# Half tiles of the expert stage transposed inside their own group, and a half tile allowed in the first group

A Trainium2 kernel in raw Bass, reviewed for correctness before it was run.

## The reference

~~~python
import jax, jax.numpy as jnp
from jax import lax
import numpy as np
D_MODEL = 1024
BATCH = 1
SEQ = 2048
DEPTH = 1
MIX_WIDTH = D_MODEL
GLA_HEADS = 4
GLA_DV = (MIX_WIDTH // 2) // GLA_HEADS
GLA_DK = GLA_DV // 2
GLA_GATE_RANK = 16
GLA_GATE_NORM = 16.0
GLA_CHUNK = 16
RET_HEADS = 4
RET_DK = (MIX_WIDTH // 2) // RET_HEADS
RET_DV = RET_DK
RET_CHUNK = 128
ROPE_BASE = 10000.0
N_EXPERTS = 32
TOP_K = 4
D_EXPERT = D_MODEL
SWIGLU_LIMIT = 7.0
SWIGLU_ALPHA = 1.702
EPS = 1e-6
GLA_QK = GLA_HEADS * GLA_DK
GLA_VW = GLA_HEADS * GLA_DV
RET_QK = RET_HEADS * RET_DK
RET_VW = RET_HEADS * RET_DV
MIX_IN = 2 * GLA_QK + 2 * GLA_VW + GLA_GATE_RANK + 2 * RET_QK + 2 * RET_VW
kernel_name = 'hymba_gla_retnet_moe_adaln'
def rmsnorm(x, w):
    xf = x.astype(jnp.float32)
    y = xf * lax.rsqrt(jnp.mean(xf * xf, axis=-1, keepdims=True) + EPS)
    return (y * w.astype(jnp.float32)).astype(x.dtype)
def layernorm_nobias(x, w):
    xf = x.astype(jnp.float32)
    mu = jnp.mean(xf, axis=-1, keepdims=True)
    var = jnp.mean(jnp.square(xf - mu), axis=-1, keepdims=True)
    return ((xf - mu) * lax.rsqrt(var + EPS) * w.astype(jnp.float32))
def rotary(x, positions):
    half = x.shape[-1] // 2
    inv = ROPE_BASE ** (-jnp.arange(half, dtype=jnp.float32) / half)
    ang = positions.astype(jnp.float32)[..., None] * inv
    cos = jnp.cos(ang)[:, :, None, :]
    sin = jnp.sin(ang)[:, :, None, :]
    x1, x2 = x[..., :half].astype(jnp.float32), x[..., half:].astype(jnp.float32)
    return jnp.concatenate([x1 * cos - x2 * sin, x1 * sin + x2 * cos], axis=-1).astype(x.dtype)
def chunk_state_scan(decay, U):
    def step(S, inp):
        d, u = inp
        return d * S + u, S
    _, prev = lax.scan(step, jnp.zeros_like(U[0]), (decay, U))
    return prev
def gla_chunked(q, k, v, log_a):
    B, S, H, dk = q.shape
    dv = v.shape[-1]
    C = GLA_CHUNK
    N = S // C
    q = q.reshape(B, N, C, H, dk)
    k = k.reshape(B, N, C, H, dk)
    v = v.reshape(B, N, C, H, dv)
    b = jnp.cumsum(log_a.astype(jnp.float32).reshape(B, N, C, H, dk), axis=2)
    causal = jnp.tril(jnp.ones((C, C), dtype=bool))[:, :, None, None]
    diff = b[:, :, :, None] - b[:, :, None, :]
    decay = jnp.exp(jnp.where(causal, diff, -jnp.inf))
    A = jnp.einsum('bntshd,bnshd->bnhts', decay * q[:, :, :, None], k)
    o_intra = jnp.einsum('bnhts,bnshv->bnthv', A, v)
    b_last = b[:, :, -1]
    k_up = k * jnp.exp(b_last[:, :, None] - b)
    U = jnp.einsum('bnshd,bnshv->nbhdv', k_up, v).astype(jnp.float32)
    chunk_decay = jnp.exp(b_last).transpose(1, 0, 2, 3)[..., None]
    S_prev = chunk_state_scan(chunk_decay, U)
    o_inter = jnp.einsum('bnthd,nbhdv->bnthv', q * jnp.exp(b), S_prev)
    return (o_intra + o_inter).reshape(B, S, H, dv)
def retention_chunked(q, k, v, log_gamma):
    B, S, H, dk = q.shape
    dv = v.shape[-1]
    C = RET_CHUNK
    N = S // C
    q = q.reshape(B, N, C, H, dk)
    k = k.reshape(B, N, C, H, dk)
    v = v.reshape(B, N, C, H, dv)
    idx = jnp.arange(C, dtype=jnp.float32)
    rel = idx[:, None] - idx[None, :]
    Dmask = jnp.where((rel >= 0)[None], jnp.exp(rel[None] * log_gamma[:, None, None]), 0.0)
    scores = jnp.einsum('bnthd,bnshd->bnhts', q, k) * Dmask
    o_intra = jnp.einsum('bnhts,bnshv->bnthv', scores, v)
    xi = jnp.exp((idx + 1.0)[:, None] * log_gamma[None, :])
    zeta = jnp.exp((C - 1.0 - idx)[:, None] * log_gamma[None, :])
    U = jnp.einsum('bnshd,bnshv->nbhdv', k * zeta[None, None, :, :, None], v).astype(jnp.float32)
    chunk_decay = jnp.broadcast_to(jnp.exp(C * log_gamma)[None, None, :, None, None], (N, 1, H, 1, 1))
    R_prev = chunk_state_scan(chunk_decay, U)
    o_inter = jnp.einsum('bnthd,nbhdv->bnthv', q * xi[None, None, :, :, None], R_prev)
    return (o_intra + o_inter).reshape(B, S, H, dv)
def hybrid_mixer(h, positions, w_in, w_gk2, b_gk, gla_onorm, ret_onorm, w_out):
    B, S, _ = h.shape
    sizes = [GLA_QK, GLA_QK, GLA_VW, GLA_VW, GLA_GATE_RANK, RET_QK, RET_QK, RET_VW, RET_VW]
    cuts = np.cumsum(sizes)[:-1].tolist()
    proj = h @ w_in
    gq, gk, gv, gg, glr, rq, rk, rv, rg = jnp.split(proj, cuts, axis=-1)
    gq = gq.reshape(B, S, GLA_HEADS, GLA_DK) * (GLA_DK ** -0.5)
    gk = gk.reshape(B, S, GLA_HEADS, GLA_DK)
    gv = gv.reshape(B, S, GLA_HEADS, GLA_DV)
    log_a = jax.nn.log_sigmoid((glr @ w_gk2 + b_gk).astype(jnp.float32)) / GLA_GATE_NORM
    log_a = log_a.reshape(B, S, GLA_HEADS, GLA_DK)
    o_gla = gla_chunked(gq, gk, gv, log_a)
    o_gla = rmsnorm(o_gla.astype(jnp.float32), gla_onorm) * jax.nn.silu(gg.reshape(B, S, GLA_HEADS, GLA_DV).astype(jnp.float32))
    log_gamma = jnp.log(1.0 - jnp.exp2(-5.0 - jnp.arange(RET_HEADS, dtype=jnp.float32)))
    rq = rotary(rq.reshape(B, S, RET_HEADS, RET_DK), positions)
    rk = rotary(rk.reshape(B, S, RET_HEADS, RET_DK), positions) * (RET_DK ** -0.5)
    rv = rv.reshape(B, S, RET_HEADS, RET_DV)
    o_ret = retention_chunked(rq, rk, rv, log_gamma)
    o_ret = layernorm_nobias(o_ret, ret_onorm) * jax.nn.silu(rg.reshape(B, S, RET_HEADS, RET_DV).astype(jnp.float32))
    o = jnp.concatenate([o_gla.reshape(B, S, GLA_VW), o_ret.reshape(B, S, RET_VW)], axis=-1).astype(h.dtype)
    return o @ w_out
def moe_ffn(h, w_router, b_router, w_gu, b_gu, w_down, b_down):
    B, S, D = h.shape
    T = B * S
    hf = h.reshape(T, D)
    logits = (hf @ w_router + b_router).astype(jnp.float32)
    top_val, top_idx = lax.top_k(logits, TOP_K)
    weights = jax.nn.softmax(top_val, axis=-1).astype(h.dtype)
    flat_e = top_idx.reshape(-1)
    order = jnp.argsort(flat_e)
    sorted_e = flat_e[order]
    tok = order // TOP_K
    group_sizes = jnp.bincount(flat_e, length=N_EXPERTS).astype(jnp.int32)
    xs = hf[tok]
    gu = lax.ragged_dot(xs, w_gu, group_sizes) + b_gu[sorted_e]
    gate, up = jnp.split(gu, 2, axis=-1)
    gate = jnp.minimum(gate, SWIGLU_LIMIT)
    up = jnp.clip(up, -SWIGLU_LIMIT, SWIGLU_LIMIT)
    act = (up + 1.0) * (gate * jax.nn.sigmoid(SWIGLU_ALPHA * gate))
    out = lax.ragged_dot(act.astype(h.dtype), w_down, group_sizes) + b_down[sorted_e]
    out = out * weights.reshape(-1)[order][:, None]
    y = jnp.zeros((T, D), dtype=out.dtype).at[tok].add(out)
    return y.reshape(B, S, D).astype(h.dtype)
def setup_inputs(seed: int = 0) -> dict:
    key = jax.random.key(seed)
    ks = jax.random.split(key, 24)
    f32 = jnp.float32
    L, D, E, F = DEPTH, D_MODEL, N_EXPERTS, D_EXPERT
    nrm = lambda k, shape, fan: jax.random.normal(k, shape, f32) * (fan ** -0.5)
    x = jax.random.normal(ks[0], (BATCH, SEQ, D), f32)
    c = jax.random.normal(ks[1], (BATCH, D), f32)
    positions = (jnp.arange(SEQ, dtype=jnp.int32)[None, :]
                 + jax.random.randint(ks[2], (BATCH, 1), 0, 1024, dtype=jnp.int32))
    return {
        'x': x,
        'c': c,
        'positions': positions,
        'w_ada': nrm(ks[3], (L, D, 6 * D), D),
        'b_ada': 0.02 * jax.random.normal(ks[4], (L, 6 * D), f32),
        'norm1': 1.0 + 0.05 * jax.random.normal(ks[5], (L, D), f32),
        'w_in': nrm(ks[6], (L, D, MIX_IN), D),
        'w_gk2': nrm(ks[7], (L, GLA_GATE_RANK, GLA_QK), GLA_GATE_RANK),
        'b_gk': 0.1 * jax.random.normal(ks[8], (L, GLA_QK), f32),
        'gla_onorm': 1.0 + 0.05 * jax.random.normal(ks[9], (L, GLA_DV), f32),
        'ret_onorm': 1.0 + 0.05 * jax.random.normal(ks[10], (L, RET_DV), f32),
        'w_out': nrm(ks[11], (L, MIX_WIDTH, D), MIX_WIDTH),
        'norm2': 1.0 + 0.05 * jax.random.normal(ks[12], (L, D), f32),
        'w_router': nrm(ks[13], (L, D, E), D),
        'b_router': 0.01 * jax.random.normal(ks[14], (L, E), f32),
        'w_gu': nrm(ks[15], (L, E, D, 2 * F), D),
        'b_gu': 0.02 * jax.random.normal(ks[16], (L, E, 2 * F), f32),
        'w_down': nrm(ks[17], (L, E, F, D), F),
        'b_down': 0.02 * jax.random.normal(ks[18], (L, E, D), f32),
        'norm_f': 1.0 + 0.05 * jax.random.normal(ks[19], (D,), f32),
    }
def reference(x, c, positions, w_ada, b_ada, norm1, w_in, w_gk2, b_gk, gla_onorm, ret_onorm,
              w_out, norm2, w_router, b_router, w_gu, b_gu, w_down, b_down, norm_f):
    for l in range(DEPTH):
        mod = jax.nn.silu(c) @ w_ada[l] + b_ada[l]
        sh1, sc1, g1, sh2, sc2, g2 = jnp.split(mod[:, None, :], 6, axis=-1)
        h = rmsnorm(x, norm1[l]) * (1.0 + sc1) + sh1
        x = x + g1 * hybrid_mixer(h, positions, w_in[l], w_gk2[l], b_gk[l],
                                  gla_onorm[l], ret_onorm[l], w_out[l])
        h = rmsnorm(x, norm2[l]) * (1.0 + sc2) + sh2
        x = x + g2 * moe_ffn(h, w_router[l], b_router[l], w_gu[l], b_gu[l], w_down[l], b_down[l])
    return rmsnorm(x, norm_f)
_drawn_inputs = setup_inputs
def setup_inputs(seed=0):
    import zlib
    import numpy as np
    out = dict(_drawn_inputs(seed))
    spreads = {}
    factors = {'b_router': 2.673, 'b_gu': 6.905, 'b_down': 8.0}
    for name, (base, spread) in spreads.items():
        noise = np.random.default_rng([zlib.crc32(name.encode()), seed]).standard_normal(out[name].shape)
        drawn = base * np.exp(spread * noise) if base else spread * noise
        out[name] = __import__('jax').numpy.asarray(drawn.astype(out[name].dtype))
    for name, factor in factors.items():
        out[name] = (out[name] * factor).astype(out[name].dtype)
    return out
~~~

## The kernel before

This version passed the check below.

Parts that the change does not touch are left out, as marked.

~~~python
from contextlib import ExitStack
import numpy as np
import concourse.bass as bass
from concourse import mybir
P = 128
F32 = mybir.dt.float32
F32R = mybir.dt.float32r
I32 = mybir.dt.int32
ALU = mybir.AluOpType
ACT = mybir.ActivationFunctionType
AX_X = mybir.AxisListType.X
D = 1024
S = 2048
NT = S // P
KD = D // P
N = 512
EPS = 1e-6
GH, GDK, GDV, RANK = 4, 64, 128, 16
RH, RDK = 4, 128
GATE_NORM = 16.0
SUB = 32
ROPE_BASE = 10000.0
PROJ = 3584
NC_IN = PROJ // N
GLR = 1536
C_GQ, C_GK, C_GV, C_GG = 0, 256, 512, 1024
C_RQ, C_RK, C_RV, C_RG = 1536, 2048, 2560, 3072
E = 32
TOPK = 4
GT = 3
HALF, HR = GT, P // 2
SLOTS = GT + 1
HALF_BIT = 4
ROWS = S + P
PLACES = E * NT
NG = (S * TOPK - E) // (GT * P) + E
PIECES = 4
SK = KD // PIECES
RAW = 2 * PIECES
FIELDS = 7
LIMIT = 7.0
SIG = 1.702
def w_in_column(chunk):
    return chunk * N + (RANK if chunk * N >= GLR else 0)
class Kit:
    def __init__(self, nc, ctx, phase):
        self.nc, self.ctx, self.phase, self.signals = nc, ctx, phase, []
    def sb(self, name, shape, dt=F32):
        return self.ctx.enter_context(self.nc.sbuf_tensor(f"{self.phase}_{name}", shape, dt))
    def ps(self, name, shape):
        return self.ctx.enter_context(self.nc.psum_tensor(f"{self.phase}_bank_{name}", shape, F32))
    def sem(self, name):
        self.signals.append(self.nc.alloc_semaphore(f"{self.phase}_{name}"))
# ... lines 54 to 129 left out
CONST_AT = constants()[1]
CONST_SHARED = CONST_AT["inv_freq"][0]
GAMMA_TILE = [float(np.exp(P * np.log(1.0 - 2.0 ** (-5.0 - h)))) for h in range(RH)]
def phase_modulation(nc, k, A, keep):
    FIRST = 4
    HK = KD // 2
# ... lines 136 to 143 left out
    HALF = RDK // 2
# ... lines 145 to 151 left out
    TWO_PI = 2 * np.pi
# ... lines 153 to 155 left out
    MAGIC = 12582912.0
# ... lines 157 to 274 left out
def phase_projection(nc, k, A, keep):
    HT = NT // 2
    CHUNKS, QUARTERS = 2 * NC_IN, 4
    QROWS = KD // QUARTERS
# ... lines 279 to 292 left out
    MODS, PIECES = 4, 2
# ... lines 294 to 299 left out
    C_SILU, C_Q, C_K, C_V = (C_GG // N, C_RG // N), C_RQ // N, C_RK // N, C_RV // N
    C_POST = (C_Q, C_K, C_V)
# ... lines 302 to 589 left out
def phase_mixer(nc, k, A, keep):
    FROM = CONST_AT["sum_to"][0]
    own_const = k.sb("const", [P, sum(w for _, w in CONST_AT.values()) - FROM])
    PAIR = GH // 2
    NSUB = P // SUB
    kcols = [SUB * (i + 1) for i in range(NSUB)]
    kfrom = [sum(kcols[:i]) for i in range(NSUB)]
    KW = sum(kcols)
    MOST_EXP = float(np.exp(80.0))
    GV, GG, RK, RV, RG = (n * N for n in range(5))
# ... lines 600 to 617 left out
    R = k.sb("ret_state", [P, RH, RDK])
# ... lines 619 to 638 left out
    with nc.Block() as block:
# ... lines 640 to 696 left out
        def _(pool):
            nc.gpsimd.memset(St[:], 0.0).then_inc(pool_set, 1)
            nc.gpsimd.memset(R[:], 0.0).then_inc(pool_set, 1)
            nc.gpsimd.memset(sg[:], 0.0).then_inc(pool_set, 1)
            nc.gpsimd.memset(qt[:], 0.0).then_inc(pool_set, 1)
            for n in names:
                pool.sem_inc(ev[n], 2)
            def low_rank(t):
                pool.wait_ge(ev["z"], t + 2)
                nc.gpsimd.tensor_copy(glr[:], glr_t[:, bass.ds(t * P, P)]).then_inc(ev["glr"], 1)
            def k_up(t, u, j):
                pool.wait_ge(early_in[u], (j + 1) * 32)
# ... lines 709 to 712 left out
            def gate_weights(u, j):
# ... lines 714 to 716 left out
                c = j >> 2 if isinstance(j, int) else (j >> 2).with_bounds(min_val=0, max_val=1)
                nc.gpsimd.tensor_tensor(at, at, g1[:, bass.ds(c, 1)], ALU.mult).then_inc(w_gated, 1)
            def step(i, u, j):
                if has(i, 1):
# ... lines 721 to 732 left out
        def _(act):
# ... lines 734 to 742 left out
            def sums(t):
                act.wait_ge(ev["run"], t + 3)
                act.wait_ge(ev["exps"], t + 2)
                act.wait_ge(ev["d"], t + 2)
# ... lines 747 to 810 left out
        def _(dve):
# ... lines 812 to 815 left out
            def log_decay(t):
                dve.wait_ge(ev["ln"], t + 3)
                dve.wait_ge(ev["run"], t + 2)
                nc.vector.scalar_tensor_tensor(out=la[:], in0=b_z[:, 0:2 * P], scalar=0.0, in1=az_l[:],
                                               op0=ALU.min, op1=ALU.subtract).then_inc(ev["la"], 1)
# ... lines 821 to 918 left out
        def _(pe):
# ... lines 920 to 926 left out
            def running_sums(t):
# ... lines 928 to 931 left out
                nc.tensor.matmul(b_run[:, 2 * P:4 * P], const("sum_after"), la[:], start=True,
                                 stop=True).then_inc(ev["run"], 1)
            def gla_turn(t, u, j):
                pe.wait_ge(early_in[u], (j + 1) * 32)
# ... lines 936 to 1003 left out
def routing_programs(nc, k, A, keep):
# ... lines 1005 to 1052 left out
    NOWHERE = 3.0e38
    def sync(sp):
        def load_o(i, u):
            sp.wait_ge(ev["t1"], i + 1)
            sp.dma_start(o[:, u], o_t[:, bass.ds(i + 1, 1)]).then_inc(o_in[u], 16)
        def load_x(i, u):
            sp.wait_ge(ev["x2"], i + 1)
            sp.dma_start(x[:, u], x_t[:, bass.ds(i, 1)]).then_inc(x_in[u], 16)
        for u in range(2):
            load_o(u, u)
# ... lines 1063 to 1071 left out
        def store_y(t, u):
            sp.wait_ge(ev["yi"], t + 3)
            sp.sem_inc(wait_carrier, 1)
            for half in range(2):
                sp.dma_start(y_t[half][:, bass.ds(t, 1)], yi[:, u, half * N:(half + 1) * N]).then_inc(y_out[u], 16)
        for u in range(2):
            sp.sem_inc(y_out[u], 32)
# ... lines 1079 to 1091 left out
        sp.sem_inc(rows_left, 1)
    def gpsimd(pool):
        nc.gpsimd.memset(run[:], 0.0).then_inc(pool_set, 1)
        for n in names:
            pool.sem_inc(ev[n], 2)
# ... lines 1097 to 1100 left out
        with pool.Fori(0, NT // 2) as j:
            for u in range(2):
                i = j * 2 + u
                pool.wait_ge(ev["rec"], i + 3)
                pool.sem_inc(wait_carrier, 1)
                for c in range(TOPK):
                    pool.indirect_dma_start(out=keep["places"],
                                            out_offset=bass.IndirectOffsetOnAxis(ap=idx[:, u, c:c + 1], axis=0),
                                            in_=rec[:, u, c], in_offset=None).then_inc(place_out, 16)
                pool.wait_ge(place_out, (i + 1) * 16 * TOPK)
                pool.sem_inc(ev["stored"], 1)
        pool.sem_inc(rows_left, 1)
    def scalar(act):
# ... lines 1114 to 1127 left out
        def step(i, u, j):
# ... lines 1129 to 1141 left out
            act.wait_ge(ev["h2"], now)
            act.dma_start(h2_t[:, bass.ds(i, 1)], h2[:]).then_inc(h2_out, 16)
            act.wait_ge(ev["t2"], now)
            act.wait_ge(ev["lg"], last)
# ... lines 1146 to 1162 left out
    def vector(dve):
# ... lines 1164 to 1167 left out
        SETUP, BEFORE, PER = own.n + 1, 15, 25
# ... lines 1169 to 1196 left out
        def list_places(t, u):
# ... lines 1198 to 1215 left out
            own(nc.vector.tensor_copy(rec[:, u, :, 0], const("token")[:, bass.ds(t, 1)].to_broadcast([P, TOPK])))
            nc.vector.tensor_copy(rec[:].bitcast(F32)[:, u, :, 1], wj[:]).then_inc(ev["rec"], 1)
        def step(i, u, j):
            now, last = i + 3, i + 2
# ... lines 1220 to 1241 left out
            own(nc.vector.max(best[:], lg[:]))
            nc.vector.tensor_scalar(neg[:], best[:, 0:1], -1.0, None, ALU.mult).then_inc(ev["lgs"], 1)
            own(nc.vector.memset(best[:, TOPK:8], NOWHERE))
            dve.sem_inc(wait_carrier, 1)
# ... lines 1246 to 1260 left out
        residual(0, 0, 0, 0)
        for_tiles(dve, step)
        own.base, own.n = SETUP + NT * PER - BEFORE, 0
        list_places(NT - 1, 1)
        first_rows(NT - 1, 1, NT // 2 - 1)
        dve.sem_inc(rows_left, 1)
        fin = Steps(dve, k.sem("fin"))
        def over_from(name):
            fin(nc.vector.tensor_tensor(over[:], run[:].unsqueeze(2).to_broadcast([P, E, NT]),
                                        const(name).unsqueeze(1).to_broadcast([P, E, NT]), ALU.is_gt))
        over_from("tile_from")
        fin(nc.vector.tensor_reduce(tiles[:], over[:], AX_X, ALU.add))
        fin(nc.vector.tensor_scalar(run[:, 0:1], run[:, 0:1], float(HR), None, ALU.add))
        fin(nc.vector.tensor_scalar(tiles[:, 0:1], tiles[:, 0:1], 1.0, None, ALU.max))
        over_from("full_from")
        fin(nc.vector.tensor_scalar(over[:, :, 0], run[:], 0.0, None, ALU.is_gt))
        fin(nc.vector.tensor_reduce(full[:], over[:], AX_X, ALU.add))
        fin(nc.vector.tensor_reduce(groups[:], over[:, :, 0:NT:GT], AX_X, ALU.add))
        fin(nc.vector.tensor_tensor(halves[:], tiles[:], full[:], ALU.subtract))
        dve.sem_inc(table_ready, 1)
        dve.wait_ge(table_t, 1)
        for i, turned in enumerate((gT, tT, hT)):
            fin(nc.vector.tensor_copy(turned[:], wt[0:E, i * P:(i + 1) * P]))
        dve.sem_inc(table_ready, 1)
        dve.wait_ge(table_t, 2)
        for i, sums in enumerate((cumg, cumt, cumh)):
            fin(nc.vector.tensor_copy(sums[:], sm[:, i * E:(i + 1) * E]))
        fin(nc.vector.tensor_copy(table[:, 4:5], cumg[:, E - 1:E]))
        fin(nc.vector.tensor_tensor(table[:, 5:6], cumt[:, E - 1:E], tiles[:, E - 1:E], ALU.add))
# ... lines 1290 to 1324 left out
    def tensor(pe):
# ... lines 1326 to 1397 left out
        nc.tensor.matmul(sm[:, E:2 * E], tT[:], const("before")[0:E, 0:E], start=True, stop=True)
        nc.tensor.matmul(sm[:, 2 * E:3 * E], hT[:], const("before")[0:E, 0:E], start=True, stop=True).then_inc(table_t, 1)
        pe.wait_ge(table_step, 1)
        for f in range(FIELDS):
# ... lines 1402 to 1405 left out
def expert_programs(nc, k, A, keep):
    const = keep["const"]
    NCH, NGU = 6, 4
# ... lines 1409 to 1426 left out
    (word_set, rec_in, g2_in, g2_set, bias_in, hi_done, lo_done, mm_done, read_done, sg_done, act_done,
     ta_done, ahi_done, alo_done, tx_done, xhi_done, xlo_done, rows_in, y_out0, y_out1, clip_step, wait_carrier,
     sg_set, word_step, next_set, token_set, share_set, rest_in, pad_set, half_step) = k.sems(
         "word_set rec_in g2_in g2_set bias_in hi_done lo_done mm_done read_done sg_done act_done "
         "ta_done ahi_done alo_done tx_done xhi_done xlo_done rows_in y_out0 y_out1 clip_step wait_carrier "
         "sg_set word_step next_set token_set share_set rest_in pad_set half_step")
    rows_left, LEFT = keep["rows_left"], 5
# ... lines 1434 to 1437 left out
    MOST_GATE = SIG * LIMIT / (1.0 + np.exp(-SIG * LIMIT))
# ... lines 1439 to 1446 left out
    EXPERT, TILES, BEFORE, PLACE, COUNT, TOTAL, HALVES = range(FIELDS)
    WORD = 1 << 23
    def field(eng, g, f, most):
        return eng.value_load(table[0:1, bass.ds(g * FIELDS + f, 1)], min_val=0, max_val=most)
    def load_word(eng, g):
        return eng.value_load(word[0:1, bass.ds(g, 1)], min_val=0, max_val=WORD - 1)
    def full_tiles(w, shift=0):
        return (w >> shift) & (HALF_BIT - 1)
    def half_tiles(w, shift=0):
        return (w >> (shift + 2)) & 1
    def place_in(w, after=0):
        return ((w >> 14) + after).with_bounds(min_val=0, max_val=PLACES - 1)
    class Group:
        def __init__(self, eng, g):
            self.word = load_word(eng, g)
            self.T, self.H = full_tiles(self.word), half_tiles(self.word)
            self.nT, self.nH = full_tiles(self.word, 3), half_tiles(self.word, 3)
            self.U, self.nU = self.T + self.H, self.nT + self.nH
            self.before = (self.word >> 6) & 255
            self.g = g
        def has(self, t):
            return self.H > 0 if t == HALF else self.T > t
        def chunk_tile(self, c, t):
            if t == HALF:
                return self.before * NCH + self.U * (c + 1) + 1
            return self.before * NCH + self.U * c + (t + 2)
        def chunks_before(self, c):
            return self.before * NCH + self.U * c + 1
        def pair_tile(self, q, t):
            if t == HALF:
                return self.before * 2 + self.U * (q + 1) + 1
            return self.before * 2 + self.U * q + (t + 2)
        def turn(self, t):
            return self.before + self.H + t if t else self.before
        def landed(self, tiles):
            return (self.before + tiles) * 16 + 16
        def pieces(self, n):
            return self.g * (PIECES * NCH) + (n + RAW)
    def sync(sp):
        sp.wait_ge(rows_left, LEFT)
        sp.sem_inc(hi_done, PIECES)
        sp.sem_inc(lo_done, RAW + PIECES)
        sp.sem_inc(read_done, 1)
        sp.wait_ge(rows_in, 16)
        sp.dma_start(g2[:], keep["mods"][:, 3]).then_inc(g2_in, 16)
        sp.wait_ge(word_set, 1)
        sp.wait_ge(rows_in, full_tiles(load_word(sp, 0)) * 16)
        sp.sem_inc(wait_carrier, 1)
        count = field(sp, 0, COUNT, NG)
        with sp.Fori(0, NG) as g:
            with sp.If(count > g):
                G = Group(sp, g)
                expert = field(sp, g, EXPERT, E - 1)
                def load(n, of):
                    sp.wait_ge(lo_done, G.pieces(n - RAW + 1))
                    sp.dma_start(raw[:, n % RAW], expert_piece(A, of, n % (PIECES * NCH))).then_inc(raw_in[n % RAW], 16)
                sp.wait_ge(act_done, G.before * 2 + 1)
                sp.dma_start(bias[:], gu_b[bass.ds(expert, 1), :].rearrange("o n -> (o n)").partition_broadcast(P)
                             ).then_inc(bias_in, 16)
# ... lines 1506 to 1512 left out
    def gpsimd(pool):
        for s in (ta_done, alo_done, act_done):
            pool.sem_inc(s, 1)
        pool.sem_inc(tx_done, 1)
        def fetch_tile(t, rows=P):
            pool.indirect_dma_start(out=xs[0:rows, t], out_offset=None, in_=keep["h2"],
                                    in_offset=bass.IndirectOffsetOnAxis(ap=next_token[0:rows, t:t + 1], axis=0)
                                    ).then_inc(rows_in, 16)
        pool.wait_ge(rec_in, 16)
        nc.gpsimd.tensor_copy(next_token[:, 0:GT], rec[:, 0:GT, 0]).then_inc(next_set, 1)
        pool.wait_ge(next_set, 1)
        pool.sem_inc(wait_carrier, 1)
        fetch_tile(0)
        nc.gpsimd.memset(rec[:, PLACES:], S).then_inc(pad_set, 1)
        pool.wait_ge(pad_set, 1)
        nc.gpsimd.memset(xs[HR:P, HALF], 0.0).then_inc(pad_set, 1)
        nc.gpsimd.memset(act_row[HR:P, HALF], 0.0).then_inc(pad_set, 1)
        pool.wait_ge(rows_in, 16)
        pool.wait_ge(word_set, 1)
        first = full_tiles(load_word(pool, 0))
        for t in range(1, GT):
            with pool.If(first > t):
                fetch_tile(t)
        for half in range(2):
            pool.dma_start(keep["y"][half][S:S + 1, 0:NG + 1].bitcast(I32), word[:]).then_inc(y_out[half], 16)
        pool.wait_ge(rest_in, 16)
        pool.wait_ge(pad_set, 3)
        count, total = field(pool, 0, COUNT, NG), field(pool, 0, TOTAL, NG * SLOTS)
        with pool.Fori(0, NG) as g:
            with pool.If(count > g):
                G = Group(pool, g)
                next_word = load_word(pool, g + 1)
                with pool.If(G.nT > 0):
                    pool.wait_ge(tx_done, G.before + G.U + 1)
                    pool.sem_inc(wait_carrier, 1)
                    place = place_in(next_word)
                    nc.gpsimd.tensor_copy(next_token[:, 0:GT], rec[:, bass.ds(place, GT), 0]).then_inc(next_set, 1)
                    place = place_in(next_word, G.nT)
                    nc.gpsimd.tensor_copy(next_token[:, HALF:SLOTS], rec[:, bass.ds(place, 1), 0]).then_inc(next_set, 1)
                    pool.wait_ge(next_set, g * 2 + 3)
                    pool.sem_inc(wait_carrier, 1)
                    for t in range(GT):
                        with pool.If(G.nT > t):
                            fetch_tile(t)
                    with pool.If(G.nH > 0):
                        fetch_tile(HALF, HR)
                for half in range(2):
                    pool.wait_ge(y_out[half], G.landed(0))
                    pool.sem_inc(wait_carrier, 1)
                place = place_in(G.word)
                nc.gpsimd.tensor_copy(token[:, 0:GT], rec[:, bass.ds(place, GT), 0]).then_inc(token_set, 1)
                nc.gpsimd.tensor_copy(share[:, 0:GT], rec[:].bitcast(F32)[:, bass.ds(place, GT), 1]).then_inc(share_set, 1)
                place = place_in(G.word, G.T)
                nc.gpsimd.tensor_copy(token[:, HALF:SLOTS], rec[:, bass.ds(place, 1), 0]).then_inc(token_set, 1)
                nc.gpsimd.tensor_copy(share[:, HALF:SLOTS], rec[:].bitcast(F32)[:, bass.ds(place, 1), 1]).then_inc(share_set, 1)
                pool.wait_ge(token_set, g * 2 + 2)
                pool.sem_inc(wait_carrier, 1)
                for c in (NGU, NGU + 1):
                    for t in range(SLOTS):
                        with pool.If(G.has(t)):
# ... lines 1573 to 1575 left out
                            pool.indirect_dma_start(
                                out=keep["y"][c - NGU],
                                out_offset=bass.IndirectOffsetOnAxis(ap=token[0:rows, t:t + 1], axis=0),
                                in_=weighted_at(c, t), in_offset=None, compute_op=ALU.add).then_inc(y_out[c - NGU], 16)
        for half in range(2):
            pool.wait_ge(y_out[half], total * 16 + 16)
    def scalar(act):
        act.wait_ge(rows_left, LEFT)
        listed = keep["places"].rearrange("(p q) c -> p q c", p=P)
        act.dma_start(rec[:, 0:GT], listed[:, 0:GT]).then_inc(rec_in, 16)
        for s in raw_in:
            act.sem_inc(s, 16)
        for s in mm_piece:
            act.sem_inc(s, 1)
        def weights_hi(g, n, freed):
# ... lines 1591 to 1593 left out
            nc.scalar.copy(whi[c % 2][:, j * SK:(j + 1) * SK], raw[:, n % RAW]).then_inc(hi_done, 1)
        def rows_hi(turn, t):
            act.wait_ge(tx_done, turn + 2)
            n = HR if t == HALF else P
            for b in range(2):
                nc.scalar.copy(xhi[:, t, 4 * b:4 * b + 4, 0:n], tx[:, b, :, 0:n]).then_inc(xhi_done, 1)
        nc.scalar.activation(act_row[:, 0, 0:1], const("eps"), ACT.Silu).then_inc(sg_set, 1)
        act.wait_ge(sg_set, 1)
        act.wait_ge(rows_in, 16)
        act.dma_start(rec[:, GT:PLACES], listed[:, GT:PLACES]).then_inc(rest_in, 16)
        rows_hi(0, 0)
        act.wait_ge(word_set, 1)
        count = field(act, 0, COUNT, NG)
        with act.Fori(0, NG) as g:
            with act.If(count > g):
                G = Group(act, g)
                nT = G.nT
                def activations_hi(q, t):
                    act.wait_ge(ta_done, G.pair_tile(q, t))
                    n = HR if t == HALF else P
                    nc.scalar.copy(ahi[:, t, 4 * q:4 * q + 4, 0:n], ta[:, :, 0:n]).then_inc(ahi_done, 1)
                def gate(q, t):
                    act.wait_ge(read_done, G.chunk_tile(2 * q, t))
                    out, gate_in = (act_row[0:HR, t], half_gu[:]) if t == HALF else (act_row[:, t], gu[:, t % 2])
                    nc.scalar.activation(out, gate_in, ACT.Silu, scale=SIG).then_inc(sg_done, 1)
                def own_rows_hi(t):
                    with act.If(G.T > t):
                        rows_hi(G.turn(t), t)
                for n in range(PIECES, 2 * PIECES + PIECES // 2):
                    if n % 2 == 0 and n // 2 - 1 < GT:
                        own_rows_hi(n // 2 - 1)
                    weights_hi(g, n, G.chunks_before(n // PIECES - 1))
                for t in range(SLOTS):
                    with act.If(G.has(t)):
                        if t < 2:
                            act.wait_ge(y_out[t], G.landed(0))
                        gate(0, t)
                for n in range(2 * PIECES + PIECES // 2, 4 * PIECES):
                    weights_hi(g, n, G.chunks_before(n // PIECES - 1))
                for t in range(SLOTS):
                    with act.If(G.has(t)):
                        activations_hi(0, t)
                for n in range(4 * PIECES, 4 * PIECES + PIECES // 2):
                    weights_hi(g, n, G.chunks_before(3))
                for t in range(SLOTS):
                    with act.If(G.has(t)):
                        gate(1, t)
                for n in range(4 * PIECES + PIECES // 2, 5 * PIECES + PIECES // 2):
                    weights_hi(g, n, G.chunks_before(n // PIECES - 1))
                activations_hi(1, 0)
                with act.If(nT > 0):
                    rows_hi(G.before + G.U, 0)
                for n in range(5 * PIECES + PIECES // 2, 6 * PIECES):
                    weights_hi(g, n, G.chunks_before(NGU))
                for t in range(1, SLOTS):
                    with act.If(G.has(t)):
                        activations_hi(1, t)
                with act.If(G.nH > 0):
                    rows_hi(G.before + G.U + 1, HALF)
                for half in range(2):
                    with act.If(nT > 0):
                        for n in range(half * PIECES // 2, (half + 1) * PIECES // 2):
                            weights_hi(g + 1, n, G.chunks_before(NGU + 1))
                act.nop()
    def vector(dve):
        dve.wait_ge(rows_left, LEFT)
        dve.wait_ge(keep["table_t"], 3)
        own = Steps(dve, word_step)
        own(nc.vector.tensor_copy(table[:].rearrange("o (g f) -> o f g", f=FIELDS),
                                  keep["fields"].rearrange("o (f g) -> o f g", f=FIELDS)))
        fields = table[:].rearrange("o (g f) -> o g f", f=FIELDS)
# ... lines 1665 to 1672 left out
        def weights_lo(g, n):
# ... lines 1674 to 1676 left out
            nc.vector.tensor_tensor(wlo[c % 2][:, rows], raw[:, n % RAW], whi[c % 2][:, rows],
                                    ALU.subtract).then_inc(lo_done, 1)
        def rows_lo(turn, t):
            n = HR if t == HALF else P
            for b in range(2):
                dve.wait_ge(xhi_done, turn * 2 + (b + 1))
                at = slice(4 * b, 4 * b + 4)
                out = xhi[:, t, at, HR:P] if t == HALF else xlo[:, t, at]
                nc.vector.tensor_tensor(out, tx[:, b, :, 0:n], xhi[:, t, at, 0:n], ALU.subtract).then_inc(xlo_done, 1)
        def join(G, c):
            dve.wait_ge(mm_done, G.chunk_tile(c, HALF))
# ... lines 1688 to 1692 left out
            ins.then_inc(half_step, 1)
            dve.wait_ge(half_step, G.halves * 8 + (c + 1 if c < NGU else 2 * c - 3))
        def gate_bias(G, g, q, t):
            c = 2 * q
            if t == HALF:
                if q == 0:
                    dve.wait_ge(y_out[1], G.landed(0))
                    dve.wait_ge(act_done, G.before * 2 + 1)
                else:
                    dve.wait_ge(act_done, G.pair_tile(0, HALF))
                join(G, c)
                nc.vector.tensor_tensor(half_gu[:], acc[0:HR, bank(c, t)], half_lo[:], ALU.add).then_inc(read_done, 1)
                return
            if q == 0 and t == 0:
# ... lines 1707 to 1709 left out
            if q == 0 and t < 2:
                dve.wait_ge(act_done, G.before * 2 + 1)
            elif t < 2:
                dve.wait_ge(act_done, G.before * 2 + G.U + 1)
            else:
                dve.wait_ge(sg_done, G.pair_tile(q, t - 2) - 1)
# ... lines 1716 to 1718 left out
        def up_times_gate(G, q, t):
# ... lines 1720 to 1733 left out
            if t < 2:
                dve.wait_ge(sg_done, G.before * 2 + G.U * (q + 1))
            else:
                dve.wait_ge(act_done, G.pair_tile(q, t - 2))
# ... lines 1738 to 1740 left out
            dve.wait_ge(read_done, G.chunk_tile(c, t))
            nc.vector.tensor_scalar(gu[:, u], gu[:, u], LIMIT + 1.0, 1.0 - LIMIT, ALU.min, ALU.max).then_inc(clip_step, 1)
            dve.wait_ge(clip_step, G.pair_tile(q, t) - 1)
            nc.vector.scalar_tensor_tensor(out=act_row[:, t], in0=act_row[:, t], scalar=float(MOST_GATE),
                                           in1=gu[:, u], op0=ALU.min, op1=ALU.mult).then_inc(act_done, 1)
        for b in range(2):
            dve.wait_ge(xhi_done, b + 1)
            nc.vector.tensor_tensor(xlo[:, 0, 4 * b:4 * b + 4], tx[:, b], xhi[:, 0, 4 * b:4 * b + 4],
                                    ALU.subtract).then_inc(xlo_done, 1)
        dve.wait_ge(g2_in, 16)
        nc.vector.tensor_scalar(g2[:], g2[:], 1.0 / SIG, None, ALU.mult).then_inc(g2_set, 1)
        dve.wait_ge(g2_set, 1)
        count = field(dve, 0, COUNT, NG)
        with dve.Fori(0, NG) as g:
            with dve.If(count > g):
                G = Group(dve, g)
# ... lines 1757 to 1763 left out
                def weigh(c, t):
                    cols = slice((c - NGU) * N, (c - NGU + 1) * N)
                    if t == HALF:
                        join(G, c)
                        nc.vector.tensor_tensor(half_lo[:], acc[0:HR, bank(c, t)], half_lo[:], ALU.add).then_inc(half_step, 1)
                        dve.wait_ge(half_step, G.halves * 8 + 2 * (c - 1))
                        nc.vector.scalar_tensor_tensor(out=weighted_at(c, t), in0=half_lo[:], scalar=share[0:HR, t:t + 1],
                                                       in1=g2[0:HR, cols], op0=ALU.mult, op1=ALU.mult).then_inc(read_done, 1)
                        return
                    dve.wait_ge(mm_done, G.chunk_tile(c, t))
                    if c == NGU and t == 0:
                        dve.wait_ge(share_set, G.g * 2 + 2)
                    if c == NGU + 1 and t == 0:
                        dve.wait_ge(y_out[1], G.landed(0))
                    if c == NGU + 1 and t == 1:
                        dve.wait_ge(y_out[0], G.landed(G.U))
                    nc.vector.scalar_tensor_tensor(
                        out=weighted_at(c, t), in0=acc[:, bank(c, t)],
                        scalar=share[:, t:t + 1],
                        in1=g2[:, cols], op0=ALU.mult, op1=ALU.mult).then_inc(read_done, 1)
                def own_rows_lo(t):
                    with dve.If(G.T > t):
                        rows_lo(G.turn(t), t)
                for c in range(NGU):
                    for n in range(PIECES):
                        if c == 0 and n % 2 == 0:
                            own_rows_lo(n // 2 + 1)
                        weights_lo(g, PIECES * (c + 1) + n)
                    for t in range(SLOTS):
                        with dve.If(G.has(t)):
                            if c == 2:
                                activations_lo(0, t)
                            if c % 2 == 0:
                                gate_bias(G, g, c // 2, t)
                            else:
                                up_times_gate(G, c // 2, t)
                activations_lo(1, 0)
                for n in range(5 * PIECES, 5 * PIECES + PIECES // 2):
                    weights_lo(g, n)
                with dve.If(nT > 0):
                    rows_lo(G.before + G.U, 0)
                for n in range(5 * PIECES + PIECES // 2, 6 * PIECES):
                    weights_lo(g, n)
                weigh(NGU, 0)
                for t in range(1, SLOTS):
                    with dve.If(G.has(t)):
                        activations_lo(1, t)
                        weigh(NGU, t)
                with dve.If(G.nH > 0):
                    rows_lo(G.before + G.U + 1, HALF)
                with dve.If(nT > 0):
                    for n in range(PIECES):
                        weights_lo(g + 1, n)
                for t in range(SLOTS):
                    with dve.If(G.has(t)):
                        weigh(NGU + 1, t)
                dve.nop()
    def tensor(pe):
        ident = const("ident")
        def rows(t):
            for s in range(KD):
                mm = nc.tensor.transpose(tx[:, s // 4, s % 4], xs[:, t, s * P:(s + 1) * P], ident)
# ... lines 1826 to 1833 left out
        pe.wait_ge(rows_left, LEFT)
        pe.wait_ge(rows_in, 16)
        pe.wait_ge(xlo_done, 2)
        rows(0)
        pe.wait_ge(word_set, 1)
        pe.wait_ge(pad_set, 3)
        count = field(pe, 0, COUNT, NG)
        with pe.Fori(0, NG) as g:
            with pe.If(count > g):
                G = Group(pe, g)
                nT = G.nT
                def next_row():
                    with pe.If(nT > 0):
                        pe.wait_ge(rows_in, (G.before + G.U + G.nU) * 16)
                        pe.wait_ge(xlo_done, (G.before + G.U) * 2 + 2)
                        rows(0)
                def next_half():
                    with pe.If(G.nH > 0):
                        pe.wait_ge(xlo_done, (G.before + G.U) * 2 + 4)
                        rows(HALF)
                def own_rows(t):
                    with pe.If(G.T > t):
                        pe.wait_ge(rows_in, (G.before + G.U) * 16)
                        pe.wait_ge(xlo_done, G.turn(t) * 2 + 2)
                        rows(t)
                for c in range(NCH):
                    pe.wait_ge(lo_done, G.pieces(PIECES * c + 1))
                    for t in range(SLOTS):
                        with pe.If(G.has(t)):
                            if c == 0:
                                pe.wait_ge(xlo_done, G.before * 2 + 6 if t == HALF else G.turn(t) * 2 + 4)
                            if t > 0:
                                pe.wait_ge(read_done, G.chunk_tile(c - 1, t) if c else G.chunks_before(0))
                            elif c >= 2:
                                pe.wait_ge(read_done, G.chunk_tile(c - 2, 0))
                            a_hi, a_lo = (xhi, xlo) if c < NGU else (ahi, alo)
                            for s in range(KD):
                                if s and s % SK == 0:
                                    mm.then_inc(mm_piece[s // SK - 1], 1)
                                    if t == 0:
                                        pe.wait_ge(lo_done, G.pieces(PIECES * c + s // SK + 1))
                                if c == 2 and s == KD - 1:
                                    activations(G, 0, t)
                                if c == NGU - 1 and t == 1 and s == KD - 1:
                                    activations(G, 1, 0)
                                if c == NGU and t > 0 and s == 0:
                                    activations(G, 1, t)
                                if c == NGU and t == 0:
                                    if s == 0:
                                        pe.wait_ge(alo_done, G.before * 2 + G.U + 1)
                                    if s == KD // 2:
                                        with pe.If(G.T < 2):
                                            activations(G, 1, t)
                                        next_row()
                                if c == NGU + 1 and t == 0 and s == 2:
                                    next_half()
                                if c == NGU and s == KD // 2:
                                    pe.wait_ge(alo_done, G.pair_tile(1, t))
                                if c == 0 and s == 1 and t + 1 < GT:
                                    own_rows(t + 1)
                                out, w_hi, w_lo = acc[:, bank(c, t)], whi[c % 2][:, s], wlo[c % 2][:, s]
                                if t == HALF:
                                    nc.tensor.matmul(out, a_hi[:, t, s], w_hi, start=(s == 0), stop=False)
                                    mm = nc.tensor.matmul(out, a_hi[:, t, s], w_lo, start=False, stop=(s == KD - 1))
                                else:
                                    mm = split_product(nc, out, a_hi[:, t, s], a_lo[:, t, s], w_hi, w_lo, s == 0,
                                                       s == KD - 1)
                            mm.then_inc(mm_done, 1)
                pe.wait_ge(read_done, G.chunk_tile(NGU, 0))
                pe.nop()
    return sync, gpsimd, scalar, vector, tensor
def phase_tokens(nc, k, A, keep):
# ... lines 1906 to 1932 left out
def phase_finish(nc, k, A, keep):
    const = keep["const"]
    SLOTS = 4
# ... lines 1936 to 1980 left out
def program(nc, A, out):
    def dram(name, shape, dt=F32):
        return nc.dram_tensor(name, shape, dt, kind="Internal").ap()
    with ExitStack() as ctx:
# ... lines 1985 to 1993 left out
        keep["out"] = out
        def run(phase):
            with ExitStack() as c:
                k = Kit(nc, c, phase.__name__[6:9])
# ... lines 1998 to 2022 left out
_INS = ['x', 'c', 'positions', 'w_ada', 'b_ada', 'norm1', 'w_in', 'w_gk2', 'b_gk', 'gla_onorm', 'ret_onorm', 'w_out',
        'norm2', 'w_router', 'b_router', 'w_gu', 'b_gu', 'w_down', 'b_down', 'norm_f']
def kernel(**inputs):
# ... lines 2026 to 2030 left out
    A = {n: nc.dram_tensor("in_" + n, a.shape, mybir.dt.from_np(a.dtype), kind="ExternalInput").ap()
         for n, a in arrays.items()}
    out = nc.dram_tensor("out", (1, S, D), F32, kind="ExternalOutput").ap()
# ... lines 2034 to 2037 left out
~~~

## The change

The expert phase handles up to three full token tiles and one 64-row half tile per group. The half tile used to be transposed and split at the end of the previous group, which forbade a half tile in the first group and padded expert 0 to full tiles. This version gives the half tile the last turn of its own group, after tile `T - 1`, on TensorE, ScalarE and VectorE alike. It also fetches the first group's half tile before the loop, so expert 0 no longer needs its extra rows.

~~~diff
--- before.py
+++ after.py
@@ -1269,12 +1269,12 @@
             fin(nc.vector.tensor_tensor(over[:], run[:].unsqueeze(2).to_broadcast([P, E, NT]),
                                         const(name).unsqueeze(1).to_broadcast([P, E, NT]), ALU.is_gt))
         over_from("tile_from")
         fin(nc.vector.tensor_reduce(tiles[:], over[:], AX_X, ALU.add))
-        fin(nc.vector.tensor_scalar(run[:, 0:1], run[:, 0:1], float(HR), None, ALU.add))
         fin(nc.vector.tensor_scalar(tiles[:, 0:1], tiles[:, 0:1], 1.0, None, ALU.max))
         over_from("full_from")
         fin(nc.vector.tensor_scalar(over[:, :, 0], run[:], 0.0, None, ALU.is_gt))
+        fin(nc.vector.tensor_scalar(over[:, 0:1, 0], over[:, 0:1, 0], 1.0, None, ALU.max))
         fin(nc.vector.tensor_reduce(full[:], over[:], AX_X, ALU.add))
         fin(nc.vector.tensor_reduce(groups[:], over[:, :, 0:NT:GT], AX_X, ALU.add))
         fin(nc.vector.tensor_tensor(halves[:], tiles[:], full[:], ALU.subtract))
         dve.sem_inc(table_ready, 1)
@@ -1461,8 +1461,9 @@
             self.word = load_word(eng, g)
             self.T, self.H = full_tiles(self.word), half_tiles(self.word)
             self.nT, self.nH = full_tiles(self.word, 3), half_tiles(self.word, 3)
             self.U, self.nU = self.T + self.H, self.nT + self.nH
+            self.half_at = self.T * self.H
             self.before = (self.word >> 6) & 255
             self.g = g
         def has(self, t):
             return self.H > 0 if t == HALF else self.T > t
@@ -1476,9 +1477,9 @@
             if t == HALF:
                 return self.before * 2 + self.U * (q + 1) + 1
             return self.before * 2 + self.U * q + (t + 2)
         def turn(self, t):
-            return self.before + self.H + t if t else self.before
+            return self.before + (self.T if t == HALF else t)
         def landed(self, tiles):
             return (self.before + tiles) * 16 + 16
         def pieces(self, n):
             return self.g * (PIECES * NCH) + (n + RAW)
@@ -1536,8 +1537,15 @@
         for half in range(2):
             pool.dma_start(keep["y"][half][S:S + 1, 0:NG + 1].bitcast(I32), word[:]).then_inc(y_out[half], 16)
         pool.wait_ge(rest_in, 16)
         pool.wait_ge(pad_set, 3)
+        first_word = load_word(pool, 0)
+        place = place_in(first_word, full_tiles(first_word))
+        nc.gpsimd.tensor_copy(next_token[:, HALF:SLOTS], rec[:, bass.ds(place, 1), 0]).then_inc(next_set, 1)
+        pool.wait_ge(next_set, 2)
+        pool.sem_inc(wait_carrier, 1)
+        with pool.If(half_tiles(first_word) > 0):
+            fetch_tile(HALF, HR)
         count, total = field(pool, 0, COUNT, NG), field(pool, 0, TOTAL, NG * SLOTS)
         with pool.Fori(0, NG) as g:
             with pool.If(count > g):
                 G = Group(pool, g)
@@ -1548,9 +1556,9 @@
                     place = place_in(next_word)
                     nc.gpsimd.tensor_copy(next_token[:, 0:GT], rec[:, bass.ds(place, GT), 0]).then_inc(next_set, 1)
                     place = place_in(next_word, G.nT)
                     nc.gpsimd.tensor_copy(next_token[:, HALF:SLOTS], rec[:, bass.ds(place, 1), 0]).then_inc(next_set, 1)
-                    pool.wait_ge(next_set, g * 2 + 3)
+                    pool.wait_ge(next_set, g * 2 + 4)
                     pool.sem_inc(wait_carrier, 1)
                     for t in range(GT):
                         with pool.If(G.nT > t):
                             fetch_tile(t)
@@ -1618,11 +1626,17 @@
                     nc.scalar.activation(out, gate_in, ACT.Silu, scale=SIG).then_inc(sg_done, 1)
                 def own_rows_hi(t):
                     with act.If(G.T > t):
                         rows_hi(G.turn(t), t)
+                def own_half_hi(after):
+                    with act.If(G.half_at == after):
+                        rows_hi(G.turn(HALF), HALF)
                 for n in range(PIECES, 2 * PIECES + PIECES // 2):
-                    if n % 2 == 0 and n // 2 - 1 < GT:
-                        own_rows_hi(n // 2 - 1)
+                    if n % 2 == 0 and n // 2 - 1 <= GT:
+                        t = n // 2 - 1
+                        if t < GT:
+                            own_rows_hi(t)
+                        own_half_hi(t)
                     weights_hi(g, n, G.chunks_before(n // PIECES - 1))
                 for t in range(SLOTS):
                     with act.If(G.has(t)):
                         if t < 2:
@@ -1647,10 +1661,8 @@
                     weights_hi(g, n, G.chunks_before(NGU))
                 for t in range(1, SLOTS):
                     with act.If(G.has(t)):
                         activations_hi(1, t)
-                with act.If(G.nH > 0):
-                    rows_hi(G.before + G.U + 1, HALF)
                 for half in range(2):
                     with act.If(nT > 0):
                         for n in range(half * PIECES // 2, (half + 1) * PIECES // 2):
                             weights_hi(g + 1, n, G.chunks_before(NGU + 1))
@@ -1783,13 +1795,19 @@
                         in1=g2[:, cols], op0=ALU.mult, op1=ALU.mult).then_inc(read_done, 1)
                 def own_rows_lo(t):
                     with dve.If(G.T > t):
                         rows_lo(G.turn(t), t)
+                def own_half_lo(after):
+                    with dve.If(G.half_at == after):
+                        rows_lo(G.turn(HALF), HALF)
                 for c in range(NGU):
                     for n in range(PIECES):
                         if c == 0 and n % 2 == 0:
                             own_rows_lo(n // 2 + 1)
+                            own_half_lo(n // 2 + 1)
                         weights_lo(g, PIECES * (c + 1) + n)
+                    if c == 0:
+                        own_half_lo(GT)
                     for t in range(SLOTS):
                         with dve.If(G.has(t)):
                             if c == 2:
                                 activations_lo(0, t)
@@ -1808,10 +1826,8 @@
                 for t in range(1, SLOTS):
                     with dve.If(G.has(t)):
                         activations_lo(1, t)
                         weigh(NGU, t)
-                with dve.If(G.nH > 0):
-                    rows_lo(G.before + G.U + 1, HALF)
                 with dve.If(nT > 0):
                     for n in range(PIECES):
                         weights_lo(g + 1, n)
                 for t in range(SLOTS):
@@ -1846,11 +1862,12 @@
                     with pe.If(nT > 0):
                         pe.wait_ge(rows_in, (G.before + G.U + G.nU) * 16)
                         pe.wait_ge(xlo_done, (G.before + G.U) * 2 + 2)
                         rows(0)
-                def next_half():
-                    with pe.If(G.nH > 0):
-                        pe.wait_ge(xlo_done, (G.before + G.U) * 2 + 4)
+                def own_half(after):
+                    with pe.If(G.half_at == after):
+                        pe.wait_ge(rows_in, (G.before + G.U) * 16)
+                        pe.wait_ge(xlo_done, G.turn(HALF) * 2 + 2)
                         rows(HALF)
                 def own_rows(t):
                     with pe.If(G.T > t):
                         pe.wait_ge(rows_in, (G.before + G.U) * 16)
@@ -1860,9 +1877,9 @@
                     pe.wait_ge(lo_done, G.pieces(PIECES * c + 1))
                     for t in range(SLOTS):
                         with pe.If(G.has(t)):
                             if c == 0:
-                                pe.wait_ge(xlo_done, G.before * 2 + 6 if t == HALF else G.turn(t) * 2 + 4)
+                                pe.wait_ge(xlo_done, G.turn(t) * 2 + 4)
                             if t > 0:
                                 pe.wait_ge(read_done, G.chunk_tile(c - 1, t) if c else G.chunks_before(0))
                             elif c >= 2:
                                 pe.wait_ge(read_done, G.chunk_tile(c - 2, 0))
@@ -1884,14 +1901,14 @@
                                     if s == KD // 2:
                                         with pe.If(G.T < 2):
                                             activations(G, 1, t)
                                         next_row()
-                                if c == NGU + 1 and t == 0 and s == 2:
-                                    next_half()
                                 if c == NGU and s == KD // 2:
                                     pe.wait_ge(alo_done, G.pair_tile(1, t))
-                                if c == 0 and s == 1 and t + 1 < GT:
-                                    own_rows(t + 1)
+                                if c == 0 and s == 1 and t < GT:
+                                    if t + 1 < GT:
+                                        own_rows(t + 1)
+                                    own_half(t + 1)
                                 out, w_hi, w_lo = acc[:, bank(c, t)], whi[c % 2][:, s], wlo[c % 2][:, s]
                                 if t == HALF:
                                     nc.tensor.matmul(out, a_hi[:, t, s], w_hi, start=(s == 0), stop=False)
                                     mm = nc.tensor.matmul(out, a_hi[:, t, s], w_lo, start=False, stop=(s == KD - 1))
~~~

## The check

The check is the build for the chip, then a run in the instruction-level simulator with its race detector on. The run must end, and the outputs must be finite and agree with the reference within bounds. The ways it can end:

A. it passes
B. a data race: two accesses to the same memory (SBUF, PSUM or DRAM) that nothing orders, a PSUM bank conflict among them
C. a semaphore race: a wait that different increments can meet, or an increment or clear that is not ordered with a wait and can change what the wait sees
D. deadlock or hang: instructions wait on each other for ever, whether the build finds the cycle, the simulator stops, or the run times out
E. NaN or inf turns up in an output or on the way
F. wrong values: finite, but they differ from the reference by more than the check allows
G. a read of memory that was never written or still holds another tile's data, or an access out of bounds
H. the build refuses the kernel: no space, an operand or instruction that the hardware rules do not allow, or a check of the builder such as low-precision accumulation
I. the chip stops the program with an error

## The review, before the run

**Routing table.** The `+HR` on `run[:, 0:1]` is replaced by a max with 1.0 on `over[:, 0:1, 0]`.
- An empty expert 0 still gets `full = tiles = 1`, `halves = 0` and one group. With 300 tokens it now gets `full = 2` and `halves = 1`.
- The max follows the `run > 0` write and precedes both reductions, each a `fin` step. The step count is unchanged.

**Turn numbers.** A group's turns are now `before .. before+T-1` for full tiles, then `before+T` for the half. The next group's tile 0 is `before+U`. Turn k is transposed at `tx_done = k+2` and split at `xlo_done = 2k+4`.
- `own_half` waits for `2(before+T)+2`, which is the previous turn's completion.
- The first matmul waits for `G.turn(t) * 2 + 4`.
- `next_row` waits for `(before+U)*2+2`, the last turn of the group.

**Order on the three engines**, with `half_at = T*H`:
- TensorE calls `own_half(t+1)` at `c == 0, s == 1` of tile t.
- ScalarE calls `own_half_hi` at n = 4, 6 and 8, for 1, 2 and 3.
- VectorE calls `own_half_lo` at n = 0, n = 2 and after the piece loop.
- For T = 1, 2 or 3 each engine serves the half exactly once, after tile T-1. With H = 0 the product is 0 and matches nothing.

**Deadlock, T = 3, H = 1.** ScalarE blocks at n = 8 until TensorE reaches tile 2, `s == 1`. That needs `rows_lo(2)`, which needs pieces 4 and 5, already converted. Pieces 6 and 7 precede the block on ScalarE too, and chunk 0's weights were ready earlier. For T = 2, the half at n = 6 needs only tile 1. No cycle.

**Buffers.**
- `xhi[:, HALF]` is overwritten after `tx_done`. TensorE raises it in program order after the previous group's last read of `xhi`.
- `tx` is rewritten only after `xlo_done`.
- `xs` is refilled after `tx_done >= before+U+1`, so every turn including the half is finished.
- The early write of `next_token[:, HALF:SLOTS]` touches a different column from fetches in flight. It follows `rest_in` and `pad_set`, so `rec` is complete.
- `xs[HR:P, HALF]` is zeroed before TensorE passes `pad_set >= 3`.

**Counts.** `next_set` is 2 before the loop and gains 2 per following group, so `g * 2 + 4` is exact. TensorE's `rows_in` waits inside the loop, `(before+U)*16` and `(before+U+nU)*16`, stay exact totals with the extra half fetch. `half_step` uses halves before the group, which is 0 for group 0.

**Least trusted place.** SyncE still runs `sp.wait_ge(rows_in, full_tiles(load_word(sp, 0)) * 16)`.
- With T = 2 and H = 1, this waits for 32 while 48 may arrive. Tile 1 and the half can be in flight together, because Pool does not wait on `rows_in` between them. Either could help meet the wait.
- The Trainium skill's page "DMA: Bandwidth & Descriptors" describes this hazard of DMAs sharing a semaphore.
- SyncE guards no bytes with this wait: the following DMAs load `bias` and `raw`, never `xs`. Values are therefore safe, but a strict detector could object to the ambiguous wait.
- It requires expert 0 to have 257–320 or 385–448 tokens. With T = 1 the wait is 16, which only tile 0 can meet first. With H = 0 the total is exact.

**Build.** `self.T * self.H` multiplies two runtime values and `== after` is an equality test. The code shown elsewhere multiplies by constants and compares with `<` and `>`. Both are ordinary expressions, with a small risk of refusal.

**Numerics.** The split products are untouched. Expert 0 simply processes fewer pad rows.

The protocol closes everywhere else, and the SyncE wait is conditional on data and harmless to values.

Chances: A 68%, B 3%, C 14%, D 4%, E 1%, F 4%, G 1%, H 4%, I 1%.

Forecast: A

## The result

The version failed with a semaphore race.

~~~text
SemaphoreRace: SP (I-7379) waits for semaphore $167 tok_rows_in >= 32, which can be met by Pool (I-7786) (incremented it to 32) and also by Pool (I-7832) (incremented it to 48): on hardware the wait may pass after either.
~~~

## The repair

A later version passed the same check. Against the failing version:

~~~diff
--- before.py
+++ after.py
@@ -1485,19 +1485,20 @@
             return self.g * (PIECES * NCH) + (n + RAW)
     def sync(sp):
         sp.wait_ge(rows_left, LEFT)
         sp.sem_inc(hi_done, PIECES)
         sp.sem_inc(lo_done, RAW + PIECES)
         sp.sem_inc(read_done, 1)
         sp.wait_ge(rows_in, 16)
         sp.dma_start(g2[:], keep["mods"][:, 3]).then_inc(g2_in, 16)
         sp.wait_ge(word_set, 1)
-        sp.wait_ge(rows_in, full_tiles(load_word(sp, 0)) * 16)
+        word0 = load_word(sp, 0)
+        sp.wait_ge(rows_in, (full_tiles(word0) + half_tiles(word0)) * 16)
         sp.sem_inc(wait_carrier, 1)
         count = field(sp, 0, COUNT, NG)
         with sp.Fori(0, NG) as g:
             with sp.If(count > g):
                 G = Group(sp, g)
                 expert = field(sp, g, EXPERT, E - 1)
                 def load(n, of):
                     sp.wait_ge(lo_done, G.pieces(n - RAW + 1))
                     sp.dma_start(raw[:, n % RAW], expert_piece(A, of, n % (PIECES * NCH))).then_inc(raw_in[n % RAW], 16)
~~~

## Why

**The lines at fault.** SyncE still waits for the full tiles of group 0 only:

`sp.wait_ge(rows_in, full_tiles(load_word(sp, 0)) * 16)`

The change gave Pool one more fetch on the same semaphore before its loop:

`with pool.If(half_tiles(first_word) > 0):`
`    fetch_tile(HALF, HR)`

Each `fetch_tile` ends in `.then_inc(rows_in, 16)`. Before the change Pool's pre-loop fetches were the full tiles alone, so the SyncE target was their exact total. After the change the total is `(T + H) * 16`, and the wait stays at `T * 16`.

**The arithmetic of the message.** A wait for 32 means T = 2 for group 0 in this run. `fetch_tile(0)` takes `rows_in` to 16, and `fetch_tile(1)` takes it to 32, which fits I-7786. The test `first > t` fails for tile 2. The half fetch then takes it to 48, which fits I-7832.

The 48 cannot come from group 1's fetches. They stand behind `pool.wait_ge(tx_done, G.before + G.U + 1)`. With T = 2 that needs group 0's tile 1 transposed, and `own_rows` first waits for `rows_in` to reach `(G.before + G.U) * 16`. With H = 1 that is already 48, and with H = 0 it is 32, so the wait for 32 would already have been met before any fetch of group 1 was issued.

**Why nothing orders the half fetch.** Between `fetch_tile(1)` and the half fetch, Pool waits on `rest_in`, `pad_set` and `next_set`. None of these waits for tile 1 to land, and no increment of them shown comes from SyncE after its wait. Tile 1 and the half can be in flight together on one semaphore, with SyncE waiting for a value below their total. Either fetch may be the one that lets it pass.

**The repair.** It changes only this wait, to `(full_tiles(word0) + half_tiles(word0)) * 16`. For T = 2 and H = 1 the target is 48, which needs every pre-loop fetch to finish, in whatever order they land. The next group's fetches cannot add to it early, as shown above. With H = 0 the target is unchanged.

This is a cure, because the wait now has one meaning, rather than a way to hide the message. Binding `word0` only avoids loading the word twice. The printed repair contains nothing unrelated. The new turn numbers, `half_at`, the table change and the moved half transposes all stand in the version that passed.

**Not settled.** In the printed code the SyncE wait protects no bytes: the DMAs shown after it load `bias` and `raw`, never `xs`. Part of SyncE's loop is left out, so what the wait is for is not shown. Whether deleting it, or making Pool wait for tile 1 before the half fetch, would also pass is not run.

## On a chip

The wait itself could pass too early on a chip: the Trainium skill's page "DMA: Bandwidth & Descriptors" says that two DMAs in flight on one semaphore can fill a count between them before the earlier has fully landed. In the printed code that would corrupt no values, since SyncE touches no `xs` and TensorE waits for the exact total `(G.before + G.U) * 16` before `own_rows` and `own_half`; this rests on the code, with a few lines of SyncE's loop left out.

## The review in hindsight

The review named the cause exactly: the SyncE wait, T = 2 and H = 1, 32 against 48, two fetches in flight. It then gave C 14% and forecast A.

Two steps led it away. The first was "Values are therefore safe, but a strict detector could object to the ambiguous wait". The check runs a race detector, and a wait that different increments can meet is itself the failure, whether or not bytes depend on it.

The second was "It requires expert 0 to have 257–320 or 385–448 tokens", which treated the condition as remote. The average load per expert is `S * TOPK / E` = 2048 * 4 / 32 = 256 tokens. The first range begins one token above that mean, so the constants gave no ground for calling the case remote. That one division would have shown as much, though the odds also depend on how far the loads spread between experts, which is not printed.

The remaining checks, such as exact `next_set` counts and TensorE's `rows_in` totals, fit the repaired version passing with those lines unchanged.

## What to carry to other kernels

When a change adds a DMA that increments a shared semaphore, find every wait on that semaphore on every engine and compare its target with the exact total that can be in flight. A wait below that total is a semaphore race, even if it protects no data that matters, when nothing makes the increments that reach its target land before the others are issued. When the fault depends on the data, estimate how likely the case is from the shapes and the way the inputs are drawn before calling it remote.
